# A change to a kernel

A Trainium2 kernel in Tile. Each change is traced through the code before it is run; then its result is given, and at the end why.

## The inputs

From the reference program:

~~~python
D_MODEL = 1024
BATCH = 1
SEQ = 256
DEPTH = 1
GRID_W = 64
CTX_LEN = 256
D_MIX = D_MODEL
GROUP_W = D_MIX // 4
HY_W = GROUP_W
SC_W = GROUP_W
GLA_HEADS = 4
GLA_DV = GROUP_W // GLA_HEADS
GLA_DK = GLA_DV // 2
GLA_QK = GLA_HEADS * GLA_DK
GLA_V = GLA_HEADS * GLA_DV
GLA_RANK = 16
GLA_TAU = 16.0
GDN_HEADS = 4
GDN_DK = GROUP_W // GDN_HEADS
GDN_DV = GDN_DK
GDN_KW = GDN_HEADS * GDN_DK
GDN_VW = GDN_HEADS * GDN_DV
HY_EMB = 33
HY_HID = 64
HY_DECAY_TARGET = 1e-2
HY_FAST_PCT = 0.3
HY_SLOW_PCT = 1.5
CHUNK = 64
N_EXPERTS = 32
TOP_K = 4
D_EXPERT = D_MODEL
SWIGLU_LIMIT = 7.0
SWIGLU_ALPHA = 1.702
LN_EPS = 1e-5
RMS_EPS = 1e-6
L2_EPS = 1e-6
DN_ALPHA = (2 * DEPTH) ** 0.25
DN_BETA = (8 * DEPTH) ** -0.25
HY_COLS = 3 * HY_W
SC_COLS = 3 * SC_W
GLA_COLS = 2 * GLA_QK + 2 * GLA_V + 2 * GLA_RANK
GDN_COLS = 2 * GDN_KW + 2 * GDN_VW + 4 * GDN_HEADS
D_IN = HY_COLS + SC_COLS + GLA_COLS + GDN_COLS
kernel_name = 'hybrid_hyena_conv_gla_gdn_moe_diffusion_trunk'
~~~

The reference program's inputs, by name, type and shape:

~~~text
x: float32 [1, 256, 1024]
c: float32 [1, 1024]
ctx: float32 [1, 256, 1024]
c_ctx: float32 [1024]
w_ada: float32 [1, 1024, 6144]
b_ada: float32 [1, 6144]
w_in: float32 [1, 1024, 3376]
hy_conv_w: float32 [1, 3, 768]
hy_conv_b: float32 [1, 768]
hy_w1: float32 [1, 33, 64]
hy_b1: float32 [1, 64]
hy_w2: float32 [1, 64, 64]
hy_b2: float32 [1, 64]
hy_w3: float32 [1, 64, 64]
hy_b3: float32 [1, 64]
hy_w4: float32 [1, 64, 512]
hy_freq: float32 [1, 3, 64]
hy_d: float32 [1, 256]
sc_conv_w: float32 [1, 3, 256]
gla_w_a: float32 [1, 2, 16, 128]
gla_b_a: float32 [1, 2, 128]
gla_norm_w: float32 [1, 64]
gdn_conv_w: float32 [1, 3, 768]
gdn_a_log: float32 [1, 2, 4]
gdn_dt_bias: float32 [1, 2, 4]
gdn_norm_w: float32 [1, 64]
w_out: float32 [1, 1024, 1024]
ln1_g: float32 [1, 1024]
ln1_b: float32 [1, 1024]
w_router: float32 [1, 1024, 32]
b_router: float32 [1, 32]
w_gate: float32 [1, 32, 1024, 1024]
b_gate: float32 [1, 32, 1024]
w_up: float32 [1, 32, 1024, 1024]
b_up: float32 [1, 32, 1024]
w_down: float32 [1, 32, 1024, 1024]
b_down: float32 [1, 32, 1024]
ln2_g: float32 [1, 1024]
ln2_b: float32 [1, 1024]
~~~

## The kernel

This version passes the check below. Parts that the changes do not touch are left out, as marked.

~~~python
import itertools
import math
from contextlib import ExitStack
import numpy as np
import concourse.bass as bass
import concourse.tile as tile
from concourse import mybir
from concourse._compat import with_exitstack
F32 = mybir.dt.float32
F32R = mybir.dt.float32r
F16 = mybir.dt.float16
I32 = mybir.dt.int32
U8 = mybir.dt.uint8
AF = mybir.ActivationFunctionType
OP = mybir.AluOpType
AX = mybir.AxisListType
PSUM = bass.MemoryType.PSUM
ET = mybir.EngineType
T = 256
D = 1024
NE = 32
# ... lines 22 to 29 left out
    off, o, parts = {}, 0, []
# ... lines 31 to 39 left out
    same = half[:, None] == half[None, :]
    le = (loc[:, None] <= loc[None, :]) & same
    ge = (loc[:, None] >= loc[None, :]) & same
    gt = (loc[:, None] > loc[None, :]) & same
# ... lines 44 to 72 left out
        pair = (i[:, None] // (2 * b)) == (i[None] // (2 * b))
        up = pair & (i[:, None] % (2 * b) < b) & (i[None] % (2 * b) >= b)
# ... lines 75 to 86 left out
    def fold(x):
        return x.reshape(2, 128, 256).transpose(1, 0, 2)
# ... lines 89 to 102 left out
def layouts(inp):
# ... lines 104 to 119 left out
    def conv(w):
        return w.reshape(3, -1, 128).transpose(2, 1, 0).reshape(128, -1)
# ... lines 122 to 142 left out
    B, ob = pack(vb)
# ... lines 144 to 165 left out
def trunk(ctx: ExitStack, tc: tile.TileContext, I, out, offs, dbg=None, nexp=NE):
    nc = tc.nc
    V, S_, P_, G_ = nc.vector, nc.scalar, nc.tensor, nc.gpsimd
# ... lines 169 to 173 left out
        return sum(n for _, n in o.values())
    ctx.enter_context(tc.manual_schedule())
    cst = ctx.enter_context(tc.tile_pool(name="cst", bufs=1))
    ring = ctx.enter_context(tc.tile_pool(name="ring", bufs=1))
    late = ctx.enter_context(tc.tile_pool(name="late", bufs=1))
    held = ctx.enter_context(tc.tile_pool(name="held", bufs=1))
    yp = ctx.enter_context(tc.tile_pool(name="yp", bufs=1))
    st = ctx.enter_context(tc.tile_pool(name="st", bufs=3))
# ... lines 182 to 195 left out
    def t512(name, dt=F32):
        return tp.tile([128, 512], dt, tag="f2", name=name)
    def t256(name):
        return tp.tile([128, 256], F32, tag="f1", name=name, bufs=3)
# ... lines 200 to 202 left out
        return fp.tile([128, 512], F32, tag="g2", name=name, bufs=3)
# ... lines 204 to 209 left out
    def early(shape, dt, i, name):
        return ring.tile(shape, dt, tag=f"r{4 + i}", name=name)
    def load(dst, src):
        nc.sync.dma_start(dst, src)
# ... lines 214 to 218 left out
    def drain(gen):
        for _ in gen:
            pass
# ... lines 222 to 257 left out
    def issue(spot):
# ... lines 259 to 262 left out
        if key[0] == 'ada':
            _, sec, h = key
            u = u.rearrange("p (k f) -> p k f", k=2)
            load(u, w_ada[:, 2 * h:2 * h + 2, sec * D:(sec + 1) * D])
        elif key[0] == 'out':
            u = u.rearrange("p (k f) -> p k f", k=2)
            load(u, w_out[:, 2 * key[1]:2 * key[1] + 2])
        else:
# ... lines 271 to 275 left out
            for a, b in COLS[c]:
                load(u[:, :, o:o + b - a], w_in[:, n * h:n * h + n, a:b])
                o += b - a
        for dst, src in beside.pop(key, []):
            load(dst, src)
        open_units[key], spot_of[key] = u, spot
    def take(key):
        return open_units[key]
    def done(key):
        issue(spot_of[key])
# ... lines 286 to 320 stand in the diff
        return vb[:, o:o + n]
    def Cv(k):
        o, n = oc[k]
        return vc[:, o:o + n]
    def C(k):
        if k in COFF2:
            o, n = COFF2[k]
            return cons2[:, o:o + n]
        o, n = COFF[k]
        return cons[:, o:o + n]
    ident = C('ident')
    mod = cst.tile([128, 6, 8, 2], F32, name="mod")
# ... lines 333 to 341 left out
    def ada_first():
        tails = []
        for sec in range(2):
            ps = [(bank, fbank)[sec](f"psada{sec}{n}") for n in range(2)]
            for h in range(4):
# ... lines 347 to 349 left out
                for kk in range(2):
# ... lines 351 to 355 left out
                    else:
                        w2 = early([128, 2, D], F32R, (0, 1, 3)[(4 * sec + h) % 3], f"adap{sec}{k}")
                        hi, lo = w2[:, 0], w2[:, 1]
# ... lines 359 to 405 left out
        for lyr, (wn, kk) in enumerate((('hw1', 33), ('hw2', 64), ('hw3', 64))):
# ... lines 407 to 449 left out
    def modulate(k):
        x = xus[k // 4][:, k % 4]
        for s in range(2):
            sl = slice(s * T, (s + 1) * T)
            hi, lo = xs[s][0][:, k], xs[s][1][:, k]
# ... lines 455 to 457 left out
    def split(src, n, name):
        hl_ = st.tile([128, 2, 512], F32R, tag="hl", name=f"hl{name}")
        hi, lo = (hl_[:, i, 0:n] for i in range(2))
        if len(src.shape) == 3:
            hi, lo = (x.rearrange("p (k f) -> p k f", k=src.shape[1]) for x in (hi, lo))
# ... lines 463 to 466 left out
        P_.matmul(ps, ah, bh, start=start, stop=False, skip_group_check=True)
        P_.matmul(ps, al, bh, start=False, stop=False, skip_group_check=True)
        P_.matmul(ps, ah, bl, start=False, stop=stop, skip_group_check=True)
# ... lines 470 to 474 left out
    def prep():
        yield from need('mod')
        for key in products:
            while len(ready) + len(using) > 2:
                yield False
            if key[0] == 'out':
                _, u, q = key
                hi, lo = split(take(('out', u))[:, :, q * 256:(q + 1) * 256], 512, f"o{u}{q}")
# ... lines 483 to 519 left out
    def proj_toks(dst, name, n):
        for k in range(8):
            hi, lo = yield from operands((name, k))
            for t, d in enumerate(dst):
                ts = slice(t % 2 * 128, t % 2 * 128 + 128)
# ... lines 525 to 534 left out
            acc_ = fp.tile([128, D], F32, tag="acc", name=f"adas{sec}")
# ... lines 536 to 555 left out
    def conv3(dst, src, w, ctx_too, bias=None):
# ... lines 557 to 567 left out
    def rsqrt(dst, src, n, tmp, mul, eps, post=1.0, meanwhile=None):
        xe, y, u = (tmp[:, i * n:(i + 1) * n] for i in range(3))
        V.tensor_scalar(xe, src, mul, eps, op0=OP.mult, op1=OP.add)
        S_.activation(y, xe, AF.Ln)
        S_.activation(y, y, AF.Exp, scale=-0.5)
        if meanwhile:
            meanwhile()
        V.tensor_tensor(u, xe, y, op=OP.mult)
        V.tensor_tensor(u, u, y, op=OP.mult)
        V.tensor_scalar(u, u, -0.5 * post, 1.5 * post, op0=OP.mult, op1=OP.add)
        V.tensor_tensor(dst, y, u, op=OP.mult)
    def rsqrt2(dst, src, tmp, eps, meanwhile):
        xe, y, u, less = (tmp[:, i * 2:(i + 1) * 2] for i in range(4))
        V.tensor_single_scalar(xe, src, eps, op=OP.add)
        S_.activation(y, xe, AF.Ln)
        S_.activation(y, y, AF.Exp, scale=-0.5)
# ... lines 584 to 587 left out
        V.scalar_tensor_tensor(dst, u, 3.0, less, op0=OP.subtract, op1=OP.mult)
# ... lines 589 to 599 left out
        S_.activation(tmp, tmp, AF.Exp, scale=-1.0)
        S_.activation(tmp, tmp, AF.Ln, bias=1.0)
        S_.activation(tmp, tmp, AF.Exp, scale=-1.0)
        yield
        V.tensor_tensor(dst, src, tmp, op=OP.mult)
    def pair(ap):
# ... lines 606 to 611 left out
        for t, ps in enumerate(bB):
# ... lines 613 to 650 left out
        for t, ps in enumerate(bD):
# ... lines 652 to 665 left out
    def side():
# ... lines 667 to 680 left out
        for u in (0, 1, 2):
            fetch(u)
        yield from rows_late()
        yield from need('outb')
        fetch(3)
        yield from need('chain')
        for u in (4, 5):
# ... lines 688 to 697 stand in the diff
        yield from parts_of_q()
        yield from attention()
    def values():
        yield from need('values', 'ktok')
        kvT = shared['kvT']
        for c in range(2):
            v = q512(f"cv{c}")
# ... lines 705 to 708 left out
        for s in (1, 0):
            ps = xbank(f"pstv{s}")
            tokens_of(ps, kvT[:, 2:4], 2, s * T)
# ... lines 712 to 745 left out
    def hyena():
# ... lines 747 to 751 left out
        raw, zT, x0, zk = hybuf[:, 0:6], hybuf[:, 6:8], hybuf[:, 4:6], hybuf[:, 2:4]
# ... lines 753 to 761 left out
        V.tensor_tensor(zT, x1, v, op=OP.mult)
        yield
        ps = sbank("pszt")
# ... lines 765 to 784 left out
        V.tensor_tensor(yre, yre, prods[2], op=OP.add)
        V.tensor_tensor(yim, yim, prods[3], op=OP.subtract)
        yield
        ps = sbank("psyh")
# ... lines 789 to 802 left out
        V.tensor_reduce(ss, p8(sq), axis=AX.X, op=OP.add)
# ... lines 804 to 808 left out
        ps = alloc(f"psyT{w}")
# ... lines 810 to 826 left out
    def place(i):
# ... lines 828 to 852 left out
    def tokens_of(ps, src, nt, t0=0):
# ... lines 854 to 856 left out
    def channels_of(ps, src, off=0):
# ... lines 858 to 862 left out
    def two(ps):
        return ps.rearrange("p (h t) -> p h t", h=2)
    def gates():
        for tt in range(4):
            for dst, o in ((ga, 416), (gb, 424)):
                V.tensor_copy(v6(dst)[:, tt // 2, :, tt % 2], kvs[:, tt, o:o + 8].rearrange("p (d x) -> p d x", d=2))
        V.tensor_tensor(ga, ga, Bv('dt'), op=OP.add)
        S_.activation(t1, Bv('al'), AF.Exp)
        S_.activation(beta, gb, AF.Exp, scale=-1.0)
        S_.activation(t0, ga, AF.Abs)
        S_.activation(t0, t0, AF.Exp, scale=-1.0)
        S_.activation(t0, t0, AF.Ln, bias=1.0)
        V.tensor_single_scalar(beta, beta, 1.0, op=OP.add)
        V.reciprocal(beta, beta)
        V.tensor_single_scalar(nbeta, beta, -1.0, op=OP.mult)
        V.scalar_tensor_tensor(t0, ga, 0.0, t0, op0=OP.max, op1=OP.add)
        V.scalar_tensor_tensor(g, t0, -1.0, t1, op0=OP.mult, op1=OP.mult)
# ... lines 880 to 912 left out
        ps = xbank("pstq")
# ... lines 914 to 918 left out
        V.tensor_reduce(ss, p8(sq), axis=AX.X, op=OP.add)
        rsqrt(rk, ss, 8, tmp, 1.0, L2_EPS, 0.125)
        V.tensor_tensor(flat8(qtok), p8(ps), rk.unsqueeze(2).to_broadcast([128, 8, 64]), op=OP.mult)
        yield
        qTn = late_['qTn'] = fp.tile([128, 2, 256], F32, tag="qT", name="qTn")
        ps = xbank("psqT")
# ... lines 925 to 1104 left out
        S, ns = None, 0
# ... lines 1106 to 1194 left out
        ps = sbank("pssmT")
# ... lines 1196 to 1211 left out
    def gla():
# ... lines 1213 to 1226 left out
        ps = sbank("psgkT")
# ... lines 1228 to 1264 left out
        ps = sbank("psgS")
# ... lines 1266 to 1272 left out
        where = [[(c // 2, c % 2) for c in ((0, 1, 2, 3), (3, 2, 1, 0))[d]] for d in range(2)]
# ... lines 1274 to 1287 left out
        for h in range(4):
            ps = sbank(f"psgA{h}")
            hs = slice(32 * h, 32 * h + 32)
# ... lines 1291 to 1304 left out
        for n in range(4):
            for d in range(2):
                t, p = where[d][n]
                P_.matmul(pog[half(p), t * 256:(t + 1) * 256], gqm[:, d, t, 1, half(p)], cur[d], start=False, stop=True, skip_group_check=True)
                if n < 3:
                    nxt = gS[d][(n + 1) % 2]
# ... lines 1311 to 1337 left out
    def out_step(po, u, q, first, last):
        hi, lo = yield from operands(('out', u, q))
        for kk in range(2):
            yy = shared['y', 2 * u + kk]
            for t in range(2):
                ts = slice(t * 128, (t + 1) * 128)
                mm3(po[:, t * 256:(t + 1) * 256], yy[:, 0, ts], yy[:, 1, ts], hi[:, kk], lo[:, kk], first and kk == 0 and t == 0, last and kk == 1)
            if kk:
# ... lines 1346 to 1348 left out
    def add_out(po, q, name):
        xres, g1row = tail['xres'], tail['g1row']
        qs = slice(q * 256, (q + 1) * 256)
        V.tensor_tensor(pair(po), pair(po), g1row[:, qs].unsqueeze(1).to_broadcast([128, 2, 256]), op=OP.mult)
        V.tensor_tensor(xres[:, :, qs], xres[:, :, qs], pair(po), op=OP.add)
# ... lines 1354 to 1361 stand in the diff
                logits(q - 2)
    def rows_early():
        xres = late.tile([128, 2, D], F32, tag="l0", name="xres")
        load(xres, I['x'].rearrange("(t p) d -> p t d", p=128))
        yield from need('ada2')
        g1row = fp.tile([128, D], F32, tag="kri", name="g1row")
        yield from row_of(g1row, mod[:, 2, :, 0], sbank)
        G_.tensor_single_scalar(xres, xres, ALPHA, op=OP.mult)
        tail.update(xres=xres, g1row=g1row, hlT=[], bs=fp.tile([128, 2, 24], F32, name="bs"))
        have.add('rows')
    def rows_late():
        yield from need('inverse', 'ada3', 'outa')
        hl = late.tile([128, 2, D], F32, tag="l1", name="hl")
        sgain = fp.tile([128, D], F32, tag="kTn", name="sgain")
        sbias = fp.tile([128, D], F32, tag="acc", name="sbias")
        wr = Cv('wr').rearrange("p (k e) -> p k e", e=NE)
        W2 = fp.tile([128, 8, 64], F32, tag="g3", name="W2")
        scol, bcol = (cst.tile([128, 8], F32, name=n) for n in ("scol", "bcol"))
        G_.tensor_tensor(scol, Cv('ln1g'), mod[:, 4, :, 0], op=OP.mult)
        G_.tensor_tensor(bcol, Cv('ln1b'), mod[:, 4, :, 0], op=OP.mult)
        G_.tensor_tensor(bcol, bcol, mod[:, 3, :, 0], op=OP.add)
        G_.tensor_tensor(W2[:, :, 0:NE], wr, scol.unsqueeze(2).to_broadcast([128, 8, NE]), op=OP.mult)
        G_.tensor_tensor(W2[:, :, NE:64], wr, bcol.unsqueeze(2).to_broadcast([128, 8, NE]), op=OP.mult)
        sums = sbias[:, 512:768].rearrange("p (k e) -> p k e", e=64)
        G_.tensor_tensor(sums, W2[:, 0:4], W2[:, 4:8], op=OP.add)
        for m in (2, 1):
            G_.tensor_tensor(sums[:, 0:m], sums[:, 0:m], sums[:, m:2 * m], op=OP.add)
        yield from row_of(sgain, scol, sbank)
        rest = row_of(sbias, bcol, sbank)
        next(rest)
# ... lines 1392 to 1399 stand in the diff
        yield
    def turned(q):
        if q % 2 == 0:
            tail['hlT'].append(st.tile([128, 4, 256], F32, tag="hl", name=f"hlT{q}"))
        ps = bank(f"pshlT{q}")
        for i in range(2):
            for t in range(2):
                P_.transpose(ps[:, i * 256 + t * 128:i * 256 + (t + 1) * 128], tail['xres'][:, t, (2 * q + i) * 128:(2 * q + i + 1) * 128], ident)
        S_.activation(tail['hlT'][q // 2][:, q % 2 * 2:q % 2 * 2 + 2], ps.rearrange("p (i x) -> p i x", i=2), AF.Copy)
    def logits(q):
        if not q:
            tail['psr'] = ybank("psr")
        for i in range(2):
            for t in range(2):
                P_.matmul(tail['psr'][:, t * NE:(t + 1) * NE], tail['hlT'][q // 2][:, q % 2 * 2 + i, t * 128:(t + 1) * 128], tail['W2'][:, 2 * q + i, 0:NE],
                          start=(t == 0 and q == 0 and i == 0), stop=(q == 3 and i == 1), skip_group_check=True)
    weave([gdn(), within(), side(), ada_late(), prep(), dense()], ORDER)
    dump('yT', yT)
# ... lines 1418 to 1425 stand in the diff
    cw = cst.tile([128, 2, NE], F32, name="cw")
    rank = cst.tile([128, 2, NE], F32, name="rank")
    cnt = cst.tile([1, NE], I32, name="cnt")
# ... lines 1429 to 1435 left out
    def meanwhile():
        logits(3)
        V.tensor_single_scalar(lessA, pAB[:, 0:NE], -1.0, op=OP.mult)
        V.tensor_tensor(shift, pAB[:, NE:2 * NE], Cv('br'), op=OP.add)
        V.scalar_tensor_tensor(hl[:, 0], xres[:, 0], mv[:, 0, 0:1], sgain, op0=OP.subtract, op1=OP.mult)
    rsqrt2(rs, mv[:, :, 1], small("tmx", 8), LN_EPS, meanwhile)
    V.scalar_tensor_tensor(nb, mv[:, :, 0], -1.0, rs, op0=OP.mult, op1=OP.mult)
    def norm(t):
        S_.activation(xres[:, t], xres[:, t], AF.Identity, scale=rs[:, t:t + 1], bias=nb[:, t:t + 1])
    norm(1)
    drain(tail['rest'])
# ... lines 1447 to 1455 left out
    top, same = best[:, 0:16].rearrange("p (t v) -> p t v", t=2), best[:, 16:24].rearrange("p (t v) -> p t v", t=2)
# ... lines 1457 to 1461 left out
    V.tensor_reduce(rem, same, axis=AX.X, op=OP.add)
# ... lines 1463 to 1475 left out
    S_.activation(rows, rows, AF.Copy, scale=ALPHA)
    V.scalar_tensor_tensor(hl[:, 0], hl[:, 0], rs[:, 0:1], sbias, op0=OP.mult, op1=OP.add)
    V.tensor_copy(cnt, pct[0:1, 0:NE])
    V.scalar_tensor_tensor(rank, prk[:, 0:2 * NE].rearrange("p (t e) -> p t e", t=2), 1.0, sel, op0=OP.add, op1=OP.mult)
    V.tensor_tensor(cw, cw, sel, op=OP.mult)
    V.tensor_tensor(hl[:, 1, 640:D], xres[:, 1, 640:D], sgain[:, 640:D], op=OP.mult)
    V.tensor_reduce(den, cw, axis=AX.X, op=OP.add)
    V.tensor_tensor(hl[:, 1, 640:D], hl[:, 1, 640:D], sbias[:, 640:D], op=OP.add)
    V.reciprocal(den, den)
    V.tensor_tensor(cw, cw, wide(den), op=OP.mult)
    dump('cw', cw)
    dump('rank', rank)
    dump('hl', hl)
    if nexp < 0:
        load(out.rearrange("(t p) d -> p t d", p=128), hl)
# ... lines 1491 to 1493 left out
    front.close()
    pfront.close()
# ... lines 1496 to 1556 stand in the diff
        V.tensor_copy(cwT, ps[0:NE, 0:256])
# ... lines 1558 to 1668 stand in the diff
            V.bn_stats(bs[:, t, 6 * n:6 * n + 6], xres[:, t, ns])
        def scale(t, meanwhile):
            V.bn_aggr(mv[:, t], bs[:, t])
            rsqrt(rs[:, t:t + 1], mv[:, t, 1:2], 1, small(f"tmf{t}", 3), 1.0, LN_EPS, 1.0, meanwhile)
            V.scalar_tensor_tensor(nb[:, t:t + 1], mv[:, t, 0:1], -1.0, rs[:, t:t + 1], op0=OP.mult, op1=OP.mult)
# ... lines 1674 to 1682 stand in the diff
        scale(0, lambda: add(1, 0))
        norm(0, 0, 512)
        norm(0, 512, 1024)
        gain(0, 0, 512, G_)
        shift(0, 0, 512, G_)
        add(1, 1)
        scale(1, lambda: gain(0, 512, 1024, V))
        for a, b in ((0, 512), (768, 1024), (512, 768)):
            norm(1, a, b)
        shift(0, 512, 1024, V)
# ... lines 1693 to 1936 stand in the diff
    from concourse.bass_utils import run_bass_kernel_spmd
    arrays, offs = layouts(inputs)
    nc = bacc.Bacc("TRN2", target_bir_lowering=False, num_devices=1)
    feed, aps = {}, {}
    for name, a in arrays.items():
        a = np.ascontiguousarray(a)
        feed[f"in_{name}"] = a
        aps[name] = nc.dram_tensor(f"in_{name}", a.shape, mybir.dt.from_np(a.dtype), kind="ExternalInput").ap()
    o = nc.dram_tensor("out_0", (T, D), F32, kind="ExternalOutput").ap()
# ... lines 1946 to 1948 left out
    return np.asarray(r.results[0]["out_0"]).reshape(1, T, D)
~~~

## The check

Each version is built for the chip and then run in the instruction-level simulator with its race detector on. The run must end, and the outputs must be finite and agree with the reference within bounds. A version can fail by a data race, a semaphore race, a deadlock, NaN or inf, wrong values, a read of memory that it has not written, or a refusal by the build. The simulator fills memory that was never written with NaN and refuses most reads of bytes that still belong to an earlier tile. Tile gives a tile its slot at its first write; tiles of one tag take their slots in the order in which the code first writes them, while other ready work may be reordered; a deadlock over slots is found when the kernel is built. The race detector takes semaphore waits and drains, with what follows from them, as order. Queue order serves between TensorE's matmuls and transposes, except in the row-tile case below; on another engine it does not order a compute instruction's write after an earlier compute instruction's read, whatever the distance. It also counts as data races, when nothing orders them, two engines on one PSUM bank and 32-partition quadrant, reads included; two matmuls from different row tiles of one tiling mode into one bank and quadrant; and two Pool instructions in which different Q7 cores both read or both write the same 16 partitions, the cores being counted from each operand's start partition. A wait on an engine's compute instruction covers its earlier compute instructions. Most reads of SBUF or PSUM bytes last written under another tensor's name are refused, padding included.

## Change 1, to the kernel above

~~~diff
--- before.py
+++ after.py
@@ -286,35 +286,28 @@
     for spot in range(4):
         issue(spot)
     places = {}
-    PLACES = [2, 3, 4, 0, 5, 6, 7, 1]
+    PLACES = [2, 3, 4, 0, 5, 6, 7, 'pair0', 'pair1', 1]
+    slots_of = []
+    for p in PLACES:
+        slots_of += [(p, 0), (p, 1)] if isinstance(p, str) else [(p, None)]
+    slots_of += [('ep', n) for n in range(4)]
+    NP = len(slots_of)
     def raw(e, i):
-        return places[(12 * e + i) % len(PLACES)]
+        return places[(12 * e + i) % NP]
     def fetch(u):
+        if u < NP:
+            p, n = slots_of[u]
+            if p == 'ep':
+                places[u] = ep.tile([128, 2048], F32, name=f"ring{u}")
+            elif n is None:
+                places[u] = ring.tile([128, 2048], F32, tag=f"r{p}", name=f"ring{u}")
+            elif n == 0:
+                x = held.tile([128, 4096], F32, tag=p, name=f"ring{u}")
+                places[u], places[u + 1] = x[:, 0:2048], x[:, 2048:4096]
         e, i = divmod(u, 12)
-        if u < len(PLACES):
-            places[u] = ring.tile([128, 2048], F32, tag=f"r{PLACES[u]}", name=f"ring{u}")
-        if e < nexp or u < len(PLACES):
+        if e < nexp:
             wv = I[('w_gate', 'w_up', 'w_down')[i // 4]][e].rearrange("(k p) f -> p k f", p=128)
             load(raw(e, i).rearrange("p (k f) -> p k f", k=2), wv[:, i % 4 * 2:i % 4 * 2 + 2])
-    parts, lead_parts, CUT = {}, [], 1280
-    def hi(e, i, where=None):
-        if i % 4 < 2:
-            if not lead_parts:
-                for p in range(2):
-                    x = held.tile([128, 4096], F32R, tag=f"pair{p}", name=f"lead{p}")
-                    lead_parts.append([x[:, 0:2048], x[:, 2048:4096]])
-            parts[i] = where or lead_parts[i % 4]
-        else:
-            parts[i] = where or [ep.tile([128, 2048], F32R, tag="cv", name=f"{n}{e}_{i}", bufs=4) for n in ("HI", "LO")]
-        S_.activation(parts[i][0], raw(e, i), AF.Copy)
-    def lo(e, i, cut=CUT):
-        h, l = parts[i]
-        if cut:
-            V.tensor_sub(l[:, 0:cut], raw(e, i)[:, 0:cut], h[:, 0:cut])
-        if cut < 2048:
-            G_.tensor_sub(l[:, cut:], raw(e, i)[:, cut:], h[:, cut:])
-    def next_fetch(e, i):
-        fetch(12 * e + i + len(PLACES))
     masks = fp.tile(list(I["masks"].shape), U8, name="masks")
     def Bv(k):
         o, n = ob[k]
@@ -688,10 +681,10 @@
             fetch(u)
         rows = tail['rows'] = yp.tile([128, 2, D], F32, tag="yT", name="rows")
         load(rows, I['rows'][:, 0:2 * D].to_broadcast([128, 2 * D]).rearrange("p (a d) -> p a d", a=2))
-        fetch(6)
+        for u in range(6, 11):
+            fetch(u)
         yield from need('outc')
-        fetch(7)
-        next_fetch(0, 0)
+        fetch(11)
     def within():
         yield from values()
         yield from queries()
@@ -1354,8 +1347,6 @@
         if name == 'c':
             for t in range(2):
                 V.bn_stats(tail['bs'][:, t, 6 * q:6 * q + 6], xres[:, t, qs])
-            if q == 3:
-                hi(0, 1)
             if q:
                 turned(q - 1)
             if q > 1:
@@ -1392,8 +1383,6 @@
         pAB = xbank("pAB")
         P_.matmul(pAB[:, 0:64], C('ones'), sums[:, 0], start=True, stop=True)
         tail.update(W2=W2, pAB=pAB)
-        hi(0, 0)
-        lo(0, 0, 0)
         yield
         tail.update(hl=hl, sgain=sgain, sbias=sbias, rest=rest)
         have.add('tail')
@@ -1418,8 +1407,6 @@
     xres, hl, rows, sgain, sbias, psr, pAB = (tail[k] for k in ('xres', 'hl', 'rows', 'sgain', 'sbias', 'psr', 'pAB'))
     turned(3)
     logits(2)
-    lo(0, 1, 0)
-    next_fetch(0, 1)
     q4 = t256("q4").rearrange("p (q t e) -> p q t e", q=4, t=2)
     def wide(ap, n=NE):
         return ap.unsqueeze(2).to_broadcast([128, 2, n])
@@ -1496,61 +1483,116 @@
     ep = ctx.enter_context(tc.tile_pool(name="ep", bufs=1))
     psm = ExitStack()
     pm = psm.enter_context(tc.tile_pool(name="pm", bufs=2, space=PSUM))
-    bgv = Cv('bg').rearrange("p (c e) -> p c e", e=NE)
-    buv = Cv('bu').rearrange("p (c e) -> p c e", e=NE)
-    eye2 = ep.tile([128, 64], F32, name="eye2")
-    eyes = ident.rearrange("p (s b) -> p b s", b=2)
-    def pbank(tag, name):
-        return pm.tile([128, 512], F32, tag=tag, name=name)
-    def c8(ap):
-        return ap.rearrange("p (c s) -> p c s", c=8)
-    X = ep.tile([128, 8, 256], F32R, name="X")
-    SM = [ep.tile([128, 2, 256], F32, name=f"SM{i}") for i in range(2)]
-    ST = [ep.tile([128, 256], F32R, name=f"ST{i}") for i in range(2)]
-    Yh, Yl, Hf = (st.tile([128, D], F32R, tag="hl", name=n) for n in ("Yh", "Yl", "Hf"))
-    H = Hf.rearrange("p (k s) -> p k s", k=8)
-    pD = [pm.tile([128, 512], F32, tag=f"d{n}", name=f"pD{n}", bufs=1) for n in range(2)]
-    slots = ep.tile([128, 256], F32, name="slots")
-    def two(x):
-        return x.rearrange("p k (s b) -> p k b s", b=2)
-    def conv(e, i, where=None):
-        hi(e, i, where)
-        lo(e, i)
-        next_fetch(e, i)
-    def pick(e):
+    bgv = Cv('bg').rearrange("p (h c e) -> p c h e", h=2, e=NE)
+    buv = Cv('bu').rearrange("p (h c e) -> p c h e", h=2, e=NE)
+    def pbank(tag, name, bufs=1):
+        return pm.tile([128, 512], F32, tag=tag, name=name, bufs=bufs)
+    def chs(ap):
+        return ap.rearrange("p (c h s) -> p c h s", c=4, h=2)
+    slots = ep.tile([128, 4, 128], F32, name="slots")
+    def etile(name, n, bufs=2):
+        return ep.tile([128, n], F32, tag=name, name=name, bufs=bufs)
+    scratch = st.tile([128, 2, 512], F32, tag="hl", name="scratch")
+    def buf(name, n, g, bufs=2):
+        return etile(name + "m", n, 1) if g else etile(name, n, bufs)
+    def pick(e, g, eng):
+        Sm = buf("SM", 256, g).rearrange("p (t x) -> p t x", t=2)
         for t in range(2):
-            G_.tensor_scalar(SM[e % 2][:, t], slots, rank[:, t, e:e + 1], None, op0=OP.is_equal)
-    def to_slots(Sm, name):
-        ps = pbank("s", f"pst{name}")
+            eng.tensor_scalar(Sm[:, t], slots[:, g], rank[:, t, e:e + 1], None, op0=OP.is_equal)
+        return Sm
+    def gather(Sm, g=0):
+        px = pbank("x", "px")
+        for k in range(8):
+            for t in range(2):
+                P_.matmul(px[:, k * 64:(k + 1) * 64], hl[:, t, k * 128:(k + 1) * 128], Sm[:, t, 0:64],
+                          start=(k == 0 and t == 0), stop=(t == 1), skip_group_check=True)
+        X = buf("X", 512, g)
+        S_.activation(X, px, AF.Copy)
+        return X.rearrange("p (k s) -> p k s", k=8)
+    def to_slots(Sm, g=0):
+        ps = pbank("f", "pst")
         for t in range(2):
             P_.transpose(ps[:, t * 128:(t + 1) * 128], Sm[:, t], ident)
-        return ps[:, 0:256]
-    def slots_kept(e, ps, name):
-        dst = ST[e % 2] if e + 1 < nexp else t256(f"st{name}")
-        S_.activation(dst, ps, AF.Copy)
-        return dst
-    def gather(Sm, name, n=128):
-        c = 512 // n
-        px = [pbank("s", f"px{name}{j}") for j in range(8 // c)]
-        for k in range(8):
-            for t in range(2):
-                P_.matmul(px[k // c][:, k % c * n:(k % c + 1) * n], hl[:, t, k * 128:(k + 1) * 128], Sm[:, t], start=(k % c == 0 and t == 0), stop=(t == 1), skip_group_check=True)
-        return px
-    def gathered(px, dst):
-        c = 8 // len(px)
-        for j in range(len(px)):
-            x, p = two(dst[:, c * j:c * j + c]), px[j].rearrange("p (k s) -> p k s", k=c)
-            S_.activation(x[:, :, 0], p, AF.Copy)
-            V.tensor_sub(x[:, :, 1], p, x[:, :, 0])
-    def next_tokens(e):
-        return gather(SM[(e + 1) % 2][:, :, 0:128], f"{e + 1}")
-    def down_biases(e):
-        if e != nexp * 2 // 3:
-            return
-        bd = ep.tile([128, D], F32, tag="gu", name="bd", bufs=2)[0:NE]
+        st_ = buf("ST", 256, g)
+        S_.activation(st_, ps[:, 0:256], AF.Copy)
+        return st_
+    def product(ps, e, i, x, first, last):
+        w = raw(e, i)
+        for kk in range(2):
+            k = 2 * (i % 4) + kk
+            for h in range(2):
+                P_.matmul(ps[64 * h:64 * h + 64], x(k), w[:, kk * 1024 + h * 512:kk * 1024 + (h + 1) * 512],
+                          start=(k == 0), stop=(k == 7), skip_group_check=True)
+    def copied(ps, name, g=0):
+        s = buf("s", 512, 1) if g else buf(name, 512, 0, 1)
+        S_.activation(s, ps, AF.Copy)
+        return s
+    def fold(s, name):
+        ps = pbank("f", name)
+        for c in range(4):
+            P_.transpose(ps[:, c * 128:(c + 1) * 128], s[:, c * 128:(c + 1) * 128], ident)
+        return chs(ps)
+    def bias(v, e):
+        return v[:, :, :, e:e + 1].to_broadcast([128, 4, 2, 64])
+    def gate(e, p, more=0):
+        g, sg = (chs(scratch[:, n] if more else t512("gs"[n])) for n in range(2))
+        V.tensor_tensor(g, p, bias(bgv, e), op=OP.add)
+        V.tensor_single_scalar(g, g, 7.0, op=OP.min)
+        S_.activation(sg, g, AF.Sigmoid, scale=1.702)
+        V.tensor_tensor(g, g, sg, op=OP.mult)
+        return g
+    def hidden(e, p, g, more=0):
+        up = chs(buf("up", 512, 1) if more else t512("up"))
+        V.tensor_tensor(up, p, bias(buv, e), op=OP.add)
+        V.tensor_scalar(up, up, 7.0, -7.0, op0=OP.min, op1=OP.max)
+        V.scalar_tensor_tensor(up, up, 1.0, g, op0=OP.add, op1=OP.mult)
+        return up
+    def scatter(e, st_, Y):
+        for t in range(2):
+            ps = [pbank("s", "psc", 2) for n in range(2)]
+            for n in range(2):
+                P_.matmul(ps[n], st_[64 * n:64 * n + 64, t * 128:(t + 1) * 128], Y[64 * n:64 * n + 64], start=True, stop=True)
+            for n in range(2):
+                ns = slice(n * 512, (n + 1) * 512)
+                V.scalar_tensor_tensor(acc[:, t, ns], ps[n], cw[:, t, e:e + 1], acc[:, t, ns], op0=OP.mult, op1=OP.add)
+    def more_tokens(e, g):
+        Sm = pick(e, g, V)
+        X = gather(Sm, g)
+        pG, pU = pbank("g", "pGm", 2), pbank("g", "pUm", 2)
+        for i in range(4):
+            product(pG, e, i, lambda k: X[:, k], i == 0, i == 3)
+        sG = copied(pG, "sG", g)
+        gt = gate(e, fold(sG, "fGm"), g)
+        for i in range(4, 8):
+            product(pU, e, i, lambda k: X[:, k], i == 4, i == 7)
+        sU = copied(pU, "sU", g)
+        st_ = to_slots(Sm, g)
+        H = hidden(e, fold(sU, "fUm"), gt, g)
+        pD = pbank("d", "pDm")
+        for i in range(8, 12):
+            product(pD, e, i, lambda k: H[:, k % 4, k // 4], i == 8, i == 11)
+        scatter(e, st_, copied(pD, "Y", g))
+    grow = st.tile([128, 2, 512], F32, tag="hl", name="grow")
+    def gate_row():
+        g2 = t512("g2")
+        for n in range(2):
+            ps = pbank("s", f"g2{n}", 2)
+            for c in range(4):
+                P_.matmul(ps[:, c * 128:(c + 1) * 128], mod[:, 5, 4 * n + c:4 * n + c + 1, 0].to_broadcast([128, 128]), ident, start=True, stop=True, skip_group_check=True)
+            S_.activation(grow[:, n], ps, AF.Copy)
+            V.tensor_copy(g2[64 * n:64 * n + 64], grow[64 * n:64 * n + 64, n])
+        return g2
+    def gated_sum():
+        for n in range(2):
+            ns = slice(n * 512, (n + 1) * 512)
+            eng = (V, G_)[n]
+            eng.tensor_tensor(acc[:, :, ns], acc[:, :, ns], grow[:, n].unsqueeze(1).to_broadcast([128, 2, 512]), op=OP.mult)
+            eng.tensor_tensor(xres[:, :, ns], xres[:, :, ns], acc[:, :, ns], op=OP.add)
+    def down_biases():
+        bd = st.tile([128, D], F32, tag="hl", name="bd")[0:NE]
         load(bd, I['b_down'])
         yield
-        ps = pbank("s", "pscwT")
+        ps = pbank("f", "pscwT")
         for t in range(2):
             P_.transpose(ps[0:NE, t * 128:(t + 1) * 128], cw[:, t], ident)
         cwT = t256("cwT")[0:NE]
@@ -1558,111 +1600,21 @@
         for t in range(2):
             for n in range(2):
                 ns = slice(n * 512, (n + 1) * 512)
-                ps = pbank("s", f"psbd{t}{n}")
+                ps = pbank("s", f"psbd{t}{n}", 2)
                 P_.matmul(ps, cwT[:, t * 128:(t + 1) * 128], bd[:, ns], start=True, stop=True)
                 V.tensor_tensor(acc[:, t, ns], acc[:, t, ns], ps, op=OP.add)
-    def second_residual(e):
-        if not e:
-            for t in range(2):
-                V.tensor_tensor(xres[:, t], xres[:, t], rows[:, 0], op=OP.mult)
-                V.tensor_tensor(xres[:, t], xres[:, t], rows[:, 1], op=OP.add)
-            G_.memset(acc, 0.0)
-    def first_tokens(e, units=(2,)):
-        if not e:
-            px = next_tokens(-1)
-            for i in units:
-                lo(0, i)
-                next_fetch(0, i)
-            gathered(px, X)
-    def scatter(e, st_, tg, halves=(0, 1)):
-        for n in halves:
-            ns = slice(n * 512, (n + 1) * 512)
-            for t in range(2):
-                ps = pbank("s", f"psc{tg}{n}{t}")
-                P_.matmul(ps, st_[:, t * 128:(t + 1) * 128], Yh[:, ns], start=True, stop=False)
-                P_.matmul(ps, st_[:, t * 128:(t + 1) * 128], Yl[:, ns], start=False, stop=True)
-                V.scalar_tensor_tensor(acc[:, t, ns], ps, cw[:, t, e:e + 1], acc[:, t, ns], op0=OP.mult, op1=OP.add)
-    def split_y(ps):
-        for n in range(2):
-            ns = slice(n * 512, (n + 1) * 512)
-            S_.activation(Yh[:, ns], ps[n], AF.Copy)
-            V.tensor_sub(Yl[:, ns], ps[n], Yh[:, ns])
-    def moving(terms, i0, i, ps):
-        halves = [(0, 1)] if i < 11 else [(0,), (1,)]
-        for ns, kk in itertools.product(halves, range(2)):
-            k = 2 * (i - i0) + kk
-            ts = terms(k)
-            for j, (x, ws) in enumerate(ts):
-                for n in ns:
-                    for w in ws:
-                        P_.matmul(ps[n], x, parts[i][w][:, kk * 1024 + n * 512:kk * 1024 + (n + 1) * 512],
-                                  start=(k == 0 and j == 0 and w == 0), stop=(k == 7 and j == len(ts) - 1 and w == ws[-1]), skip_group_check=True)
-    def evac(ps, name):
-        s = ep.tile([128, D], F32, tag="gu", name=name, bufs=2)
-        for n in range(2):
-            S_.activation(s[:, n * 512:(n + 1) * 512], ps[n], AF.Copy)
-        return s
-    def fold(s, tag, name, wide):
-        if not wide:
-            ps = pbank(tag, name)
-            for c in range(8):
-                P_.matmul(ps[:, c * 64:c * 64 + 64], s[:, c * 128:(c + 1) * 128], eye2, start=True, stop=True, skip_group_check=True)
-            return [c8(ps)]
-        ps = [pbank(tag, f"{name}{j}") for j in range(2)]
-        for c in range(8):
-            P_.transpose(ps[c // 4][:, c % 4 * 128:(c % 4 + 1) * 128], s[:, c * 128:(c + 1) * 128], ident)
-        return [p.rearrange("p (c s) -> p c s", c=4) for p in ps]
-    def bias(v, e, j, like):
-        nc_, ns_ = like.shape[1], like.shape[2]
-        return v[:, nc_ * j:nc_ * (j + 1), e:e + 1].to_broadcast([128, nc_, ns_])
-    def gate(e, j, p, dst, name):
-        sg = t512(f"sg{name}").rearrange("p (c s) -> p c s", s=p.shape[2])
-        dst = dst or t512(f"gt{name}").rearrange("p (c s) -> p c s", s=p.shape[2])
-        V.tensor_tensor(dst, p, bias(bgv, e, j, p), op=OP.add)
-        V.tensor_single_scalar(dst, dst, 7.0, op=OP.min)
-        return dst, sg
-    def hidden(e, j, p, g, name):
-        up = t512(f"up{name}").rearrange("p (c s) -> p c s", s=p.shape[2])
-        V.tensor_tensor(up, p, bias(buv, e, j, p), op=OP.add)
-        V.tensor_scalar(up, up, 7.0, -7.0, op0=OP.min, op1=OP.max)
-        V.scalar_tensor_tensor(up, up, 1.0, g, op0=OP.add, op1=OP.mult)
-        return up
-    def both_parts(x, k):
-        x = two(x[:, k:k + 1])[:, 0]
-        return [(x[:, 0], (0, 1)), (x[:, 1], (0,))]
-    g2 = [SM[(nexp + n) % 2].rearrange("p t s -> p (t s)") for n in range(2)]
-    def last_rows(e):
-        if e + 1 == nexp:
-            load(hl, I['rows'][:, 2 * D:4 * D].to_broadcast([128, 2 * D]).rearrange("p (a d) -> p a d", a=2))
-    def gate_row(e):
-        if e + 1 == nexp:
-            ps = [pbank("s", f"g2{n}") for n in range(2)]
-            for c in range(8):
-                P_.matmul(ps[c // 4][:, c % 4 * 128:(c % 4 + 1) * 128], mod[:, 5, c:c + 1, 0].to_broadcast([128, 128]), ident, start=True, stop=True, skip_group_check=True)
-            yield
-            for n in range(2):
-                S_.activation(g2[n], ps[n], AF.Copy)
-    def gated_sum(e):
-        if e + 1 == nexp:
-            for n in range(2):
-                ns = slice(n * 512, (n + 1) * 512)
-                eng = (V, G_)[n]
-                eng.tensor_tensor(acc[:, :, ns], acc[:, :, ns], g2[n].unsqueeze(1).to_broadcast([128, 2, 512]), op=OP.mult)
-                eng.tensor_tensor(xres[:, :, ns], xres[:, :, ns], acc[:, :, ns], op=OP.add)
-    def finish(e, stf):
-        if e + 1 < nexp:
-            return
-        Y = ep.tile([128, D], F32, tag="gu", name=f"Y{e}", bufs=2)
+        yield
+    def finish(e, pD, st_, rows2, g2):
+        Y = etile("Y", 512, 1)
         S_.preload_act_table_set("natural_log_exp_and_others")
-        for n in range(2):
-            V.tensor_tensor(Y[:, n * 512:(n + 1) * 512], pD[n], g2[n], op=OP.mult)
+        V.tensor_tensor(Y, pD, g2, op=OP.mult)
         mv = small("mvf", 4).rearrange("p (t v) -> p t v", t=2)
         rs, nb = small("rsf", 2), small("nbf", 2)
         bs = t256("bsf")[:, 0:24].rearrange("p (t v) -> p t v", t=2)
-        ps = [[pbank("sg"[n], f"psf{t}{n}") for n in range(2)] for t in range(2)]
+        ps = [[pbank("sg"[t], f"psf{t}{n}", 2) for n in range(2)] for t in range(2)]
         for t in range(2):
             for n in range(2):
-                P_.matmul(ps[t][n], stf[:, t * 128:(t + 1) * 128], Y[:, n * 512:(n + 1) * 512], start=True, stop=True)
+                P_.matmul(ps[t][n], st_[64 * n:64 * n + 64, t * 128:(t + 1) * 128], Y[64 * n:64 * n + 64], start=True, stop=True)
         def add(t, n):
             ns = slice(n * 512, (n + 1) * 512)
             V.scalar_tensor_tensor(xres[:, t, ns], ps[t][n], cw[:, t, e:e + 1], xres[:, t, ns], op0=OP.mult, op1=OP.add)
@@ -1674,9 +1626,9 @@
         def norm(t, a, b):
             S_.activation(acc[:, t, a:b], xres[:, t, a:b], AF.Identity, scale=rs[:, t:t + 1], bias=nb[:, t:t + 1])
         def gain(t, a, b, eng):
-            eng.tensor_tensor(acc[:, t, a:b], acc[:, t, a:b], hl[:, 0, a:b], op=OP.mult)
+            eng.tensor_tensor(acc[:, t, a:b], acc[:, t, a:b], rows2[:, 0, a:b], op=OP.mult)
         def shift(t, a, b, eng):
-            eng.tensor_tensor(acc[:, t, a:b], acc[:, t, a:b], hl[:, 1, a:b], op=OP.add)
+            eng.tensor_tensor(acc[:, t, a:b], acc[:, t, a:b], rows2[:, 1, a:b], op=OP.add)
             load(out[t * 128:(t + 1) * 128, a:b], acc[:, t, a:b])
         add(0, 0)
         add(0, 1)
@@ -1693,244 +1645,71 @@
         for a, b, eng in ((0, 512, V), (768, 1024, G_), (512, 768, V)):
             gain(1, a, b, eng)
             shift(1, a, b, eng)
-    def expert_one(e, wide):
-        nm = f"{e}{'w' * wide}"
+    for g in range(4):
+        for h in range(2):
+            V.tensor_copy(slots[:, g, 64 * h:64 * h + 64], C('iota')[:, 64 * g:64 * g + 64])
+    acc = rows
+    for u in range(12, NP):
+        fetch(u)
+    Sm = pick(0, 0, V)
+    X = gather(Sm)
+    before = None
+    bd_ = down_biases()
+    for e in range(nexp):
+        val = nc.values_load_multi_w_load_instructions(cnt[0:1, e:e + 1], engines=[ET.PE, ET.Activation, ET.DVE], min_val=0, max_val=T,
+                                                       skip_runtime_bounds_check_because="a count of at most 256 tokens")[1][0]
         nxt = e + 1 < nexp
-        for i in range(2 if e else 0):
-            next_fetch(e, i)
-        last_rows(e)
-        if nxt and e:
-            pick(e + 1)
-        def h_terms(k):
-            return both_parts(HB[k // 4], k % 4) if wide else [(H[:, k], (0, 1))]
-        def x_terms(k):
-            return both_parts(X, k) if wide else [(X[:, k, 0:128], (0, 1))]
-        pG = [pbank("g", f"pG{nm}{n}") for n in range(2)]
-        pU = [pbank("u", f"pU{nm}{n}") for n in range(2)]
-        db = down_biases(e)
-        next(db, None)
-        hi(e, 2)
+        if nxt:
+            Sn = pick(e + 1, 0, G_)
+        if e == 20:
+            next(bd_)
+        pG, pU = pbank("g", "pG", 2), pbank("g", "pU", 2)
+        for i in range(4):
+            product(pG, e, i, lambda k: X[:, k], i == 0, i == 3)
+        sG = copied(pG, "sG")
         if not e:
-            hi(e, 3)
-            first_tokens(e, (2, 3))
-            if nxt:
-                pick(e + 1)
-        st_ = to_slots(SM[e % 2][:, :, 0:128] if wide else SM[e % 2][:, :, 128:256], nm)
-        moving(x_terms, 0, 0, pG)
-        if e:
-            split_y(pD)
-        st_ = slots_kept(e, st_, nm)
-        if e:
-            lo(e, 2)
-            next_fetch(e, 2)
-            hi(e, 3)
-        for i in range(2):
-            if e:
-                scatter(e - 1, ST[1 - e % 2], nm, (i,))
-            moving(x_terms, 0, i + 1, pG)
-            if i == 0 and e:
-                lo(e, 3)
-                next_fetch(e, 3)
-            conv(e, i + 4)
-        moving(x_terms, 0, 3, pG)
-        conv(e, 6)
-        sG = evac(pG, f"sG{nm}")
-        for i in (4, 5):
-            moving(x_terms, 4, i, pU)
-            if i == 4:
-                next(db, None)
-        conv(e, 7)
-        second_residual(e)
-        fG = fold(sG, "s", f"fG{nm}", wide)
-        hi(e, 8)
-        gs = [gate(e, j, p, None, f"{nm}{j}") for j, p in enumerate(fG)]
-        lo(e, 8)
-        next_fetch(e, 8)
-        hi(e, 9)
-        for g, sg in gs:
-            S_.activation(sg, g, AF.Sigmoid, scale=1.702)
-        for i in (6, 7):
-            moving(x_terms, 4, i, pU)
-        lo(e, 9)
-        next_fetch(e, 9)
-        for g, sg in gs:
-            V.tensor_tensor(g, g, sg, op=OP.mult)
-        sU = evac(pU, f"sU{nm}")
-        fU = fold(sU, "g", f"fU{nm}", wide)
+            for t in range(2):
+                V.tensor_tensor(xres[:, t], xres[:, t], rows[:, 0], op=OP.mult)
+                V.tensor_tensor(xres[:, t], xres[:, t], rows[:, 1], op=OP.add)
+            G_.memset(acc, 0.0)
+        tc.mark_branch_hint_location(f"more{e}", 0, engines=[ET.PE])
+        for i in range(4, 7):
+            product(pU, e, i, lambda k: X[:, k], i == 4, i == 7)
+        fG = fold(sG, "fG")
+        product(pU, e, 7, lambda k: X[:, k], False, True)
+        gt = gate(e, fG)
+        sU = copied(pU, "sU")
+        if e == 21:
+            next(bd_)
+        with tc.If(val > 64, label=f"more{e}"):
+            more_tokens(e, 1)
+            with tc.If(val > 128):
+                more_tokens(e, 2)
+                with tc.If(val > 192):
+                    more_tokens(e, 3)
+        for i in range(8):
+            fetch(12 * e + i + NP)
+        if before:
+            scatter(*before)
+        fU = fold(sU, "fU")
+        st_ = to_slots(Sm)
         if nxt:
-            px = next_tokens(e)
-        gr = gate_row(e)
-        next(gr, None)
-        hi(e, 10)
+            Xn = gather(Sn)
+        else:
+            rows2 = raw(e, 0).rearrange("p (a d) -> p a d", a=2)
+            load(rows2, I['rows'][:, 2 * D:4 * D].to_broadcast([128, 2 * D]).rearrange("p (a d) -> p a d", a=2))
+            g2 = gate_row()
+            gated_sum()
+        H = hidden(e, fU, gt)
+        pD = pbank("d", "pD")
+        for i in range(8, 12):
+            product(pD, e, i, lambda k: H[:, k % 4, k // 4], i == 8, i == 11)
+            fetch(12 * e + i + NP)
         if nxt:
-            hi(e, 11)
-        HB = [H]
-        if wide:
-            HB = [Hf.rearrange("p (k s) -> p k s", k=4), ep.tile([128, 4, 256], F32R, tag="gu", name=f"HB{nm}", bufs=2)]
-        for j, p in enumerate(fU):
-            up, h = hidden(e, j, p, gs[j][0], f"{nm}{j}"), two(HB[j])
-            S_.activation(h[:, :, 0], up, AF.Copy)
-            if nxt:
-                lo(e, 10 + j)
-                next_fetch(e, 10 + j)
-            V.tensor_sub(h[:, :, 1], up, h[:, :, 0])
-        if not nxt:
-            drain(gr)
-            lo(e, 10)
-            hi(e, 11)
-            lo(e, 11)
-        elif not wide:
-            lo(e, 11)
-            next_fetch(e, 11)
-        if nxt:
-            gathered(px, X)
-        gated_sum(e)
-        for i in range(8, 12):
-            moving(h_terms, 8, i, pD)
-        finish(e, st_)
-    def expert_two(e, few):
-        nm = f"{e}{'tf' if few else 't'}"
-        nxt = e + 1 < nexp
-        for i in range(2 if e else 0):
-            next_fetch(e, i)
-        last_rows(e)
-        ns_ = 64 if few else 128
-        XB, HI, LO = (ep.tile([128, 2048], F32R, tag="cv", name=f"{n}{nm}", bufs=4) for n in ("XB", "HI", "LO"))
-        GT = ep.tile([128, 2, 1024], F32, tag="cv", name=f"GT{nm}", bufs=4)
-        STB = ep.tile([128, 256], F32R, name=f"STB{nm}", tag="STB")
-        XB = XB.rearrange("p (k s) -> p k s", k=8)[:, :, 0:2 * ns_]
-        SmB = t256(f"SmB{nm}").rearrange("p (t s) -> p t s", t=2)
-        for t in range(2):
-            V.tensor_scalar(SmB[:, t], slots[:, 128:256] if few else slots[:, 0:128], 128.0, rank[:, t, e:e + 1], op0=OP.add, op1=OP.is_equal)
-        if nxt:
-            pick(e + 1)
-        place = lead_parts + [[HI, LO]]
-        xs_ = [lambda k: both_parts(X, k), (lambda k: [(XB[:, k], (0, 1))]) if few else (lambda k: both_parts(XB, k))]
-        def banks(name):
-            return [[pbank("gu"[j], f"{name}{nm}{j}{n}") for n in range(2)] for j in range(2)]
-        def step(terms, i0, i, ps, js=(0, 1)):
-            for j in js:
-                moving(terms[j], i0, i, ps[j])
-        def ahead(i):
-            if i < 12:
-                conv(e, i, place[i % 3])
-        def chunks(j, q):
-            if j and few:
-                return GT[:, 1, 0:512].rearrange("p (c s) -> p c s", s=64)
-            return GT[:, j, 512 * q:512 * q + 512].rearrange("p (c s) -> p c s", s=128)
-        def gates(j, s):
-            gs = [gate(e, q, p, chunks(j, q), f"{nm}{j}{q}") for q, p in enumerate(fold(s, "s", f"fG{nm}{j}", not (j and few)))]
-            for g, sg in gs:
-                S_.activation(sg, g, AF.Sigmoid, scale=1.702)
-                V.tensor_tensor(g, g, sg, op=OP.mult)
-        def hiddens(j, f, dst):
-            for q, p in enumerate(f):
-                h = two(dst[q])
-                up = hidden(e, q, p, chunks(j, q), f"{nm}{j}{q}")
-                S_.activation(h[:, :, 0], up, AF.Copy)
-                V.tensor_sub(h[:, :, 1], up, h[:, :, 0])
-        ps = banks("pG")
-        db = down_biases(e)
-        next(db, None)
-        hi(e, 2, place[2])
-        first_tokens(e)
-        st_, stB = to_slots(SM[e % 2][:, :, 0:128], nm), to_slots(SmB, f"B{nm}")
-        step(xs_, 0, 0, ps, (0,))
-        if e:
-            split_y(pD)
-        st_ = slots_kept(e, st_, nm)
-        S_.activation(STB, stB, AF.Copy)
-        if e:
-            lo(e, 2)
-            next_fetch(e, 2)
-        pxB = gather(SmB[:, :, 0:128:128 // ns_], f"B{nm}", ns_)
-        step(xs_, 0, 1, ps, (0,))
-        gathered(pxB, XB)
-        if e:
-            scatter(e - 1, ST[1 - e % 2], nm)
-        for i in range(3):
-            step(xs_, 0, i, ps, (1,) if i < 2 else (0, 1))
-            ahead(i + 3)
-        step(xs_, 0, 3, ps)
-        next(db, None)
-        sG = [evac(ps[j], f"sG{nm}{j}") for j in range(2)]
-        ahead(6)
-        second_residual(e)
-        ps = banks("pU")
-        for i in range(4, 7):
-            step(xs_, 4, i, ps)
-            if i < 6:
-                gates(i - 4, sG[i - 4])
-            ahead(i + 3)
-        step(xs_, 4, 7, ps, (0,))
-        sU = evac(ps[0], f"sU{nm}0")
-        step(xs_, 4, 7, ps, (1,))
-        fU = fold(sU, "g", f"fU{nm}0", True)
-        sU = evac(ps[1], f"sU{nm}1")
-        HB = [Hf.rearrange("p (k s) -> p k s", k=4), ep.tile([128, 4, 256], F32R, tag="gu", name=f"HB{nm}", bufs=2)]
-        hiddens(0, fU, HB)
-        if nxt:
-            px = next_tokens(e)
-        fU = fold(sU, "u", f"fU{nm}1", not few)
-        drain(gate_row(e))
-        hiddens(1, fU, [XB] if few else [XB[:, 0:4], XB[:, 4:8]])
-        ahead(10)
-        if nxt:
-            gathered(px, X)
-        ps = [pD, [pbank("g", f"pDB{nm}{n}") for n in range(2)]]
-        hs = [lambda k: both_parts(HB[k // 4], k % 4), xs_[1]]
-        for j in range(2):
-            for i in (8, 9):
-                step(hs, 8, i, ps, (j,))
-        ahead(11)
-        step(hs, 8, 10, ps)
-        step(hs, 8, 11, ps, (1,))
-        if nxt:
-            hi(e + 1, 0)
-            lo(e + 1, 0)
-        split_y(ps[1])
-        step(hs, 8, 11, ps, (0,))
-        if nxt:
-            hi(e + 1, 1)
-        scatter(e, STB, f"B{nm}")
-        if nxt:
-            lo(e + 1, 1)
-        gated_sum(e)
-        finish(e, st_)
-    def lead(e):
-        if e < nexp:
-            for i in range(2):
-                hi(e, i)
-                lo(e, i)
-    engs = [ET.PE, ET.Activation, ET.DVE, ET.Pool, ET.SP]
-    for t in range(2):
-        V.tensor_scalar(SM[0][:, t, 0:128], C('iota')[:, 0:128], rank[:, t, 0:1], None, op0=OP.is_equal)
-    for b in range(2):
-        V.tensor_copy(slots[:, 128:256].rearrange("p (s b) -> p b s", b=2)[:, b], C('iota')[:, 0:64])
-    V.tensor_copy(slots[:, 0:128], C('iota')[:, 0:128])
-    for t in range(2):
-        G_.tensor_scalar(SM[0][:, t, 128:256], slots[:, 128:256], rank[:, t, 0:1], None, op0=OP.is_equal)
-    V.tensor_tensor(eye2, eyes[:, 0], eyes[:, 1], op=OP.add)
-    for a in [Yh, Yl, Hf, ST[1], SM[1][:, 0]]:
-        V.tensor_copy(a[:, 0:2], ident[:, 0:2])
-    for p in pD:
-        V.memset(p[:, 0:2], 0.0)
-    acc = rows
-    for e in range(nexp):
-        val = nc.values_load_multi_w_load_instructions(cnt[0:1, e:e + 1], engines=engs, min_val=0, max_val=T,
-                                                       skip_runtime_bounds_check_because="a count of at most 256 tokens")[1][0]
-        with tc.If(val < 65) as few:
-            expert_one(e, False)
-            lead(e + 1)
-        with few.Else():
-            with tc.If(val < 129) as some:
-                expert_one(e, True)
-                lead(e + 1)
-            with some.Else():
-                with tc.If(val < 193) as more:
-                    expert_two(e, True)
-                with more.Else():
-                    expert_two(e, False)
+            before = (e, st_, copied(pD, "Y"))
+            Sm, X = Sn, Xn
+        else:
+            finish(e, pD, st_, rows2, g2)
     psm.close()
 def kernel(**inputs):
     import concourse.bacc as bacc
~~~

### Trace

1. Hunks in order.
 - Ring: `PLACES` gains `'pair0'`, `'pair1'` and four `ep` tiles. `hi`, `lo`, `next_fetch` go.
 - `side`: fetches 6..10, then 11 after `outc`.
 - Tail: the early `hi`/`lo` calls go.
 - Expert helpers: F32R high/low pairs become F32. New PSUM tags are `x`, `f`, `g`, `s`, `d`; new `ep` tags are `SM`, `X`, `ST`, `sG`, `sU`, `Y` and the `m` forms; `hl` holds `scratch`, `grow`, `bd`.
 - `finish`: row tiles of 64, `rows2` in place of `hl`.
 - Loop: one straight body per expert, with nested `tc.If` for counts above 64.

2. Ring indices. Eight integers, two pairs of two and four `ep` entries give NP = 16. u=7 makes the pair0 tile and sets `places[7]` and `places[8]`; u=9 does so for pair1; u=11 is `r1`; u=12..15 are `ep`, fetched after `ep` exists. At e=0, `fetch(16)` refills slot 0 after expert 0 has used unit 0. At e=16, unit 192 is slot 0, refilled by 208. At e=31, `fetch(388)` has e=32 and does nothing. `raw(31, 0)` is slot 372 % 16 = 4, free for `rows2` after the gate products. The indices close. The earlier owners of the pair tags are in left-out lines, so the wait of `fetch(7)` to `fetch(10)` cannot be traced.

3. Space in `ep`, per partition. New: 4 × 8192 (ring) + 2048 (slots) + 2048 (SM) + 4096 (X) + 2048 (ST) + 3 × 2048 (sG, sU, Y) + 1024 + 2048 + 1024 + 2048 + 2048 (SMm, Xm, STm, s, up) = 57344. Old: 256 (eye2) + 8192 (X) + 4096 (SM) + 2048 (ST) + 1024 (slots) + 32768 (cv) + 8192 (gu) + 1024 (STB) = 57600. It is smaller, so space closes.

4. PSUM count. x 1, f 1, g 2, s 2, d 1 make 7 of 8 banks. Each tag has one `bufs` value at all its uses.

5. Matmul legality. `product` writes `ps[64 * h:64 * h + 64]` from a 64-column stationary operand, N = 512, F32. The two halves are column tiles in different quadrants of one bank. The Trainium skill's PSUM page says that different column tiles may use a bank at once and that `first_mm` clears only the quadrants written, so both starts at k == 0 are safe. `scatter` has K = 64 row tiles 0 and 64; each n has its own bank, and the VectorE read stands between uses of a bank. That closes.

6. Values. `fold` puts feature h*512 + c*128 + p at column (c, h, s). `H[:, k % 4, k // 4]` takes c = k % 4, h = k // 4, and the bias view `p c h e` matches. `gather` starts once per bank and its later columns find clear bits. The width of `iota` up to column 256 is in a left-out line.

7. SBUF tags. `hl` has three slots for `scratch`, `bd`, `grow`. `Y` has one: `scatter(*before)` reads it before `copied(pD, "Y")` writes again. `SM`, `X`, `ST` have two, and each old tile is read out in time. `f2` must hold `g`, `s`, then `g2` and `up`; the old wide path held two gates and a sigmoid at once, so three slots exist. That closes.

8. Branch engines. `more_tokens` uses PE, ACT and DVE only: `pick(e, g, V)`, and no load. The registers are loaded on those three. That closes.

9. Tag `f`, one slot. Before the If: `fG = fold(sG, "fG")`, read by `gate(e, fG)`. Inside: `fGm` is read by `gate`, then `pst`, then `fUm`; each is read before the next is written. At e=21 `pscwT` comes after `gate` and is copied to `cwT`. After the If:
 `fU = fold(sU, "fU")`
 `st_ = to_slots(Sm)`
 `H = hidden(e, fU, gt)`
 `to_slots` asks for `pbank("f", "pst")` while `fU` is still unread. Its only reader is the add in `hidden`, two statements later. Can `pst` ever get the bank?

10. A middle trip, e=10. PE stops at the first transpose of `pst`, for the release of `fU`. On VectorE, `scatter(*before)` is fed by PE work ahead of `pst`, and next comes `hidden`'s add, needing only `fU`. The add can run, `fU` is released and PE goes on, provided that VectorE's work is allowed past the blocked PE instruction. With a strictly sequential allocation even this trip stops.

11. Last trip, e=31. Between `to_slots` and `hidden` stand `g2 = gate_row()` and `gated_sum()`. `gate_row` has PE matmuls into `s` (after `pst` on PE), ACT copies into `grow`, then `V.tensor_copy(g2[64 * n:64 * n + 64], grow[64 * n:64 * n + 64, n])` on VectorE, ahead of `hidden`. In written order per engine: `pst` on PE waits for `hidden`'s add; that add stands behind the `g2` copies on VectorE; those wait for `grow` on ACT; that waits for the `gate_row` matmuls; those stand behind `pst` on PE. The chain is a cycle.

12. Could reordering break it? By data alone, `hidden` needs only `fU`, `gt` and the `up` tile, and a free scheduler could lift the `gate_row` matmuls past the blocked transpose. But `ctx.enter_context(tc.manual_schedule())` covers the whole function and the front part is woven by hand through `ORDER`; both point to written order being kept. The old code read each fold out before that tag was claimed again. How far the manual mode allows lifting is not printed, so this remains the uncertainty.

13. `finish`. The `s` banks were read into `grow`, the `g` banks by `copied`. `rows2` is loaded before `gain` reads it. `Y` is free. Nothing further fails there.

14. Weighing. Indices, space, values, row tiles and written bytes close. The one open fault is the single `f` bank claimed by `pst` before `fU` is read, with a full cycle on the last expert in written order. If written order holds, the build should find a deadlock over slots. The forecast is a deadlock, with a pass remaining if the scheduler lifts `hidden`'s add.

Verdict before the run: it deadlocks (chance of passing: 40 in 100).

### Result

The version deadlocked.

~~~text
DeadlockException: Deadlock detected!
Tile pst_19567 (needed by I-19568, InstMatmult from kernel.py::1515) is waiting for a slot of tag 'f' of pool 'pm' (bufs=1); all of that tag's slots are held by fU_19562.
If the tiles on a line above must be live at the same time, raise bufs= for their tag or give some of them another tag.
  line 1725, in kernel: with tile.TileContext(nc) as tc:
~~~

## Trying a fix

Step 9 found this fault and step 11 closes its cycle: `pst_19567` waits for the single slot of tag 'f', held by `fU_19562`. The repair must release `pst` before `fU` is written; calling `to_slots` first does so without another bank.

~~~diff
--- before.py
+++ after.py
@@ -1692,6 +1692,6 @@
         if before:
             scatter(*before)
+        st_ = to_slots(Sm)
         fU = fold(sU, "fU")
-        st_ = to_slots(Sm)
         if nxt:
             Xn = gather(Sn)
~~~

`pst` is now copied to `st_` by the statement after its transposes, and `fU` keeps the bank until `hidden`, with no later claim of 'f' between. Tag `ST` still holds only `before` and the current tile, and the PSUM count stays at 7. What remains is a second fault hidden by the deadlock: a race or wrong values in the new body, or `scratch` first written inside an `If`. These weigh less than the closed cycle. Chance of passing: 77 in 100.

The patched version passed the check.

The run confirms that writing `to_slots(Sm)` first cures the fault for the check; the patched version was not run on a chip. It does not show which expert stopped. "must release `pst` before `fU` is written" is too strong: a second slot for `f` would take the eighth bank, or `to_slots` could follow `hidden`; neither was run. The patch gives up folding `sU` ahead of the copy of `pst`.

## Why change 1 failed

A tile takes its slot at its first write, so with one slot the last reader of the tile before must be able to run without anything that waits for that slot. Before the change, pool `pm` gave its tags two slots by default, the slot transposes were copied out before the gate's fold, and the fold of `sU` went to another tag, `g` or `u`.

On a chip. The build stops while the instructions are being ordered, so no program exists and nothing reaches a chip.

The trace in hindsight. The forecast was right and for the right cause: steps 9 and 11 decided it. Step 7 counts too few: it says that the old wide path held "two gates and a sigmoid at once", but that path wrote both sigmoids before either multiply, so four tiles were live. Its conclusion, at least three slots, still holds. Step 1 is wrong in a detail: `PLACES` gains only the two pair names, and the four `ep` entries are added to `slots_of`; step 2 counts them correctly. Step 12 rested on a guess about `manual_schedule`; the result settles only that nothing lifted the add past the blocked transpose in time. Whether step 10's middle trip would stop alone stays open, as the expert is not named. Left-out lines limited step 2 (pair owners) and step 6 (`iota` width); the patch touches neither, and the patched version passed.

To carry over. When a rewrite puts several tiles on one tag with one slot, check for each tile that the last use of the tile before it on that tag can run without anything that waits for the new tile's slot, on the last trip with its extra work too. Writing that last use before the new tile's first write is the simplest way to be sure; more slots or another tag also serve.
